# A change to a kernel

A Trainium2 kernel in Tile for eight cores. Each change is traced through the code before it is run; then its result is given, and at the end why.

## The inputs

From the reference program:

~~~python
D_MODEL = 1024
BATCH = 1
SEQ = 1024
DEPTH = 1
D_MIX = D_MODEL
RET_WIDTH = D_MIX // 2
RET_HEADS = 4
RET_HEAD_DIM = RET_WIDTH // RET_HEADS
RET_CHUNK = 128
ROPE_BASE = 10000.0
SSM_WIDTH = D_MIX - RET_WIDTH
SSM_GROUP = 16
SSM_GROUPS = SSM_WIDTH // SSM_GROUP
SSM_STATE = 64
DT_MIN = 1e-3
DT_MAX = 1e-1
D_FF = 4 * D_MODEL
NORM_EPS = 1e-6
IN_COLS = 4 * RET_WIDTH + SSM_WIDTH
kernel_name = "hymba_retnet_s5_sandwich_block"
_first_inputs = setup_float32
~~~

The reference program's inputs, by name, type and shape, before any split over the cores:

~~~text
x: bfloat16 [1, 1024, 1024]
norm_mix_pre: bfloat16 [1, 1024]
norm_mix_post: bfloat16 [1, 1024]
w_in: bfloat16 [1, 1024, 2560]
ret_gn_gain: bfloat16 [1, 512]
ssm_lambda_re: bfloat16 [1, 32, 64]
ssm_lambda_im: bfloat16 [1, 32, 64]
ssm_log_dt: bfloat16 [1, 32]
ssm_b_re: bfloat16 [1, 32, 64, 16]
ssm_b_im: bfloat16 [1, 32, 64, 16]
ssm_c_re: bfloat16 [1, 32, 16, 64]
ssm_c_im: bfloat16 [1, 32, 16, 64]
ssm_d: bfloat16 [1, 512]
w_glu: bfloat16 [1, 512, 1024]
w_out: bfloat16 [1, 1024, 1024]
norm_mlp_pre: bfloat16 [1, 1024]
norm_mlp_post: bfloat16 [1, 1024]
w_ff1: bfloat16 [1, 1024, 4096]
w_ff2: bfloat16 [1, 4096, 1024]
~~~

## The kernel

This version passes the check below. Parts that the changes do not touch are left out, as marked.

~~~python
import math
import ml_dtypes
import numpy as np
from concourse import bass, mybir
from concourse.masks import make_identity
from concourse.kernels.custom_comms.operand import DstId, remote_transfer
from concourse.libnrt import (
    TRN2_NUM_CORES_PER_NODE,
    PhysicalAddress,
    get_dma_mask_from_physical,
    logical_to_physical_core_id,
)
NODE = TRN2_NUM_CORES_PER_NODE
G8 = [list(range(8))]
BF = mybir.dt.bfloat16
F32 = mybir.dt.float32
ALU = mybir.AluOpType
ACTF = mybir.ActivationFunctionType
EPS = 1e-6
H = 4
NB = 64
NM = 9 + NB + 1
TWO_PI = 2.0 * math.pi
SIN_PI = 3.1415925
MAGIC = 12582912.0
QUAD = ("core_b", "hbm")
HP = ((0, 2), (2, 4), (4, 8))
GLUF = 2.0
# ... lines 29 to 63 left out
def _shared_constants():
    p = np.arange(128)
    mean4 = (p[:, None] % 32 == p[None, :] % 32) / 1024.0
    sel = p[:, None] % 32 == np.arange(32)[None, :]
    return np.concatenate([mean4, sel], axis=1).astype(np.float32)
def _arms(tc):
    for arm in tc.SwitchCoreId([mybir.EngineType.Pool], n=2 * NODE):
        rank = arm.logical % 8
        base = arm.logical - rank
        phys = [
            logical_to_physical_core_id(base + r, arm.node_id_4 & 1, trn_type="TRN2")
            for r in range(8)
        ]
        yield arm, rank, phys
def _masks(me, targets, per):
    taken, out = 0, []
    for t in targets:
        free = get_dma_mask_from_physical(me, t) & ~taken
        mine = [e for e in range(16) if free >> e & 1][:per]
        assert len(mine) == per
        m = sum(1 << e for e in mine)
        taken |= m
        out.append(m)
    return out
def _send(tcc, me, targets, per, sem, srcs, dsts):
    masks = _masks(me, targets, per)
    tr = []
    for t, m, s, d in zip(targets, masks, srcs, dsts):
        pa = PhysicalAddress.from_phys(t)
        tr.append(remote_transfer(dst_ids=[DstId(rid=pa.rid, pnc=pa.pnc)], dma_engine_mask=m,
                                  remote_sem=sem.sem, src=s, dst=d))
    tcc.remote_dma_fused(tr)
def kernel(tc, ins, outs):
    nc = tc.nc
    V, S, P, T = nc.vector, nc.scalar, nc.gpsimd, nc.tensor
# ... lines 99 to 104 left out
    with tc.sbuf_pool(name="main", bufs=1) as mp:
        pse = tc.psum_pool(name="ps", bufs=1)
        psp, nbank = pse.__enter__(), 4
        ep = tc.sbuf_pool(name="early", bufs=1)
        sb = ep.__enter__()
        def st(shape, dt, name):
            return sb.tile(shape, dt, name=name)
        def mt_(shape, dt, name):
            return mp.tile(shape, dt, name=name)
        def ps(shape, dt, name):
            return psp.tile(shape, dt, name=name, tag="bank", bufs=nbank)
        def bank4(name):
            return psp.tile([128, 4, 512], F32, name=name, tag="quad", bufs=1)
        def dep(dma, gate):
            tc.add_manual_dep(dma.ins, gate.ins.name, mybir.DependencyInfo(mybir.DependencyClass.Sync, mybir.DependencyReason.DATA))
# ... lines 120 to 130 left out
        S.activation(out=dum[:, 0:1], in_=zero1[:], func=ACTF.Exp)
# ... lines 132 to 134 left out
        S.dma_start(out=par[:, 0], in_=ins["ssm_lambda_re"][0].rearrange("(a b) p -> (b p) a", b=2))
        S.dma_start(out=par[:, 1], in_=ins["ssm_lambda_im"][0].rearrange("(a b) p -> (b p) a", b=2))
        pida = nc.scalar.partition_id()
        jqa = pida % 4
        identf = mt_([128, 128], F32, "identf")
        make_identity(nc, identf[:])
        identf = identf[:]
        ident = mt_([128, 128], BF, "ident")
        V.tensor_copy(out=ident[:], in_=identf)
# ... lines 144 to 148 left out
        wsrc = ins["w_in"][0].rearrange("(kt p) (b h c) -> p kt b h c", p=128, b=5, h=4)
        def wslice(b, jq):
            return wsrc[:, :, b, bass.ds(jq, 1), :].rearrange("p k h c -> p k (h c)")
        wu = st([128, 8, 128], BF, "wu")
        wkv = st([128, 2, 8, 128], BF, "wkv")
# ... lines 154 to 156 left out
        P.dma_start(out=gr[:, 0], in_=ins["norm_mix_pre"][0].rearrange("(k p) -> k p", p=128))
        P.dma_start(out=gr[:, 1], in_=ins["norm_mlp_pre"][0].rearrange("(k p) -> k p", p=128))
        mtt = st([128, NM], F32, "mtt")
        P.iota(mtt[:, 0:9], pattern=[[1, 9]], base=0, channel_multiplier=0, allow_small_or_imprecise_dtypes=True)
        mt = mtt[:]
        S.dma_start(out=mtt[:, 9:NM], in_=multc[bass.ds(pida // 4, 1)].rearrange("q p n -> (q p) n"))
        bri = st([128, 2, 4, 16], BF, "bri")
        P.dma_start(out=bri[:, 0], in_=ins["ssm_b_re"][0].rearrange("(a b) p c -> (b p) a c", b=2))
        P.dma_start(out=bri[:, 1], in_=ins["ssm_b_im"][0].rearrange("(a b) p c -> (b p) a c", b=2))
        cn = st([128, 2, 2, 64], BF, "cn")
        P.dma_start(out=cn[:, 0, 0], in_=ins["ssm_c_re"][0].rearrange("g c p -> (g c) p"))
        P.dma_start(out=cn[:, 1, 0], in_=ins["ssm_c_im"][0].rearrange("g c p -> (g c) p"))
# ... lines 169 to 171 left out
        cct = mt_([128, 140], F32, "cct")
# ... lines 173 to 175 left out
        wqg = st([128, 2, 8, 128], BF, "wqg")
# ... lines 177 to 182 left out
        wo = mt_([128, 8, 1024], BF, "wo")
        w1 = mt_([128, 8, 1024], BF, "w1")
        def rows(t, name, q):
            return nc.sync.dma_start(out=t[:, 2 * q:2 * q + 2], in_=ins[name][0, 256 * q:256 * q + 256].rearrange("(k p) c -> p k c", p=128))
        rows(wg, "w_glu", 0)
# ... lines 188 to 192 left out
        gpl = mt_([128, 256], BF, "gpl")
        gsrc = ins["norm_mlp_post"][0].rearrange("(b f) -> b f", b=4).unsqueeze(1).to_broadcast([4, 32, 256])
        nc.sync.dma_start(out=gpl[:], in_=gsrc)
        rows(wo, "w_out", 0)
        def warmup(n, wps=None):
            wps = ps([128, 512], F32, "wps")[:] if wps is None else wps
            for _ in range(n):
                T.matmul(wps, lhsT=ones[:], rhs=warm[:], start=True, stop=True)
        warmup(6)
        Bx = st([128, 2, 8, 128], BF, "Bx")
# ... lines 203 to 207 left out
        inb = mt_([128, 128], F32, "inb")
        P.memset(inb[:], 0.0)
        ins0 = mt_([128, 8], F32, "ins0")
        P.memset(ins0[:], 0.0)
        W = st([128, 2, 4, NB + 1], F32, "W")
        P.memset(W[:, :, :, 0], 0.0)
        mean4 = shct[:, 0:128]
        msg = st([128, 128], F32, "msg")
        msgs = st([128, 8], F32, "msgs")
        ym = mt_([128, 2, 4, 128], BF, "ym")
        hA = [mt_([128, 4, k1 - k0, 128], BF, "hA%d" % k0) for k0, k1 in HP]
        pr = mt_([128, 4, 4, 256], BF, "pr")
        fin = mt_([128, 4, 2, 4, 256], BF, "fin")
        x1l = mt_([128, 4, 256], BF, "x1l")
        e4l = mt_([128, 4], F32, "e4l")
        ccx = tc.collective(replica_groups=G8, sems=17,
                            shared_outs=[inb[:], ins0[:], ym[:], *[t[:] for t in hA], pr[:], fin[:], x1l[:], e4l[:]])
        cc = ccx.__enter__()
        s_mss, s_msr, s_yr, s_ys, s_x1, *s_rest = cc.sems
        s_h, s_part, s_fin = s_rest[:3], s_rest[3:8], s_rest[8:]
        gT_ps = ps([128, 2, 8], BF, "gT_ps")
        for q in range(2):
            T.transpose(out=gT_ps[:, q], in_=gr[:, q], identity=ident[0:8, 0:8])
        gT = mt_([128, 2, 8], F32, "gT")
        V.tensor_copy(out=gT[:], in_=gT_ps[:])
        xg = st([128, 8, 512], BF, "xg")
        def gain(k):
            if k not in (0, 2, 4):
                S.activation(out=xg[:, k], in_=xT[:, k], func=ACTF.Copy, scale=gT[:, 0, k:k + 1])
            else:
                V.tensor_scalar(out=xg[:, k], in0=xT[:, k], scalar1=gT[:, 0, k:k + 1], scalar2=None, op0=ALU.mult)
        dt = st([128, 4], F32, "dt")
        S.activation(out=dt[:], in_=par[:, 2], func=ACTF.Exp)
        gain(1)
        S.dma_start(out=wu[:], in_=wslice(4, jqa))
        gain(3)
        gain(0)
        pp = st([128, 16], F32, "pp")
        pa, pb, plr, pli = (pp[:, 4 * q:4 * q + 4] for q in range(4))
        V.tensor_scalar(out=plr, in0=par[:, 0], scalar1=-1e-4, scalar2=None, op0=ALU.min)
        V.tensor_copy(out=pli, in_=par[:, 1])
        V.tensor_tensor(out=pa, in0=plr, in1=dt[:], op=ALU.mult)
        V.scalar_tensor_tensor(out=pb, in0=pli, scalar=1.0 / TWO_PI, in1=dt[:], op0=ALU.mult, op1=ALU.mult)
        ea = st([128, 4, 9], F32, "ea")
        V.tensor_tensor(out=ea[:], in0=pa.unsqueeze(2).to_broadcast([128, 4, 9]), in1=mt[:, 0:9].unsqueeze(1).to_broadcast([128, 4, 9]), op=ALU.mult)
        S.activation(out=ea[:], in_=ea[:], func=ACTF.Exp)
        S.activation(out=dum[:, 1:2], in_=ea[:, 0, 0:1], func=ACTF.Sin)
        gram = bank4("gram")
        for kh in range(2):
            for n in range(4):
                for k in range(4 * kh, 4 * kh + 4):
                    xn = xT[:, k, 128 * n:128 * n + 128]
                    T.matmul(gram[:, n, 0:128], lhsT=xn, rhs=xn, start=(k == 0), stop=(k == 7))
            warmup(3)
        f = st([128, 4, 4], F32, "f")
        P.tensor_tensor(out=f[:, 0], in0=plr, in1=plr, op=ALU.mult)
        P.tensor_tensor(out=f[:, 1], in0=pli, in1=pli, op=ALU.mult)
        P.tensor_tensor(out=f[:, 0], in0=f[:, 0], in1=f[:, 1], op=ALU.add)
        D0 = st([128, 2, 4, NB + 1], F32, "D0")
        P.memset(D0[:], 0.0)
        def wrap_ops(t, k, act=False):
            turns = [
                lambda: S.activation(out=k, in_=t, func=ACTF.Copy, bias=MAGIC),
                lambda: S.activation(out=k, in_=k, func=ACTF.Copy, bias=-MAGIC),
            ] if act else [
                lambda: V.tensor_scalar(out=k, in0=t, scalar1=MAGIC, scalar2=MAGIC, op0=ALU.add, op1=ALU.subtract),
            ]
            return turns + [lambda: V.tensor_tensor(out=t, in0=t, in1=k, op=ALU.subtract)]
        def table_ops(m0, m1, name):
            n = m1 - m0
            th = st([128, 4, n], F32, "th" + name)
            thk = st([128, 4, n], F32, "thk" + name)
            sn = st([128, 4, n], F32, "sn" + name)
            cs = st([128, 4, n], F32, "cs" + name)
            ops = [lambda: (P if name == "b" else V).tensor_tensor(out=th[:], in0=pb.unsqueeze(2).to_broadcast([128, 4, n]),
                                                                   in1=mt[:, m0:m1].unsqueeze(1).to_broadcast([128, 4, n]), op=ALU.mult)]
            ops += wrap_ops(th[:], thk[:], act=(name == "b"))
            def sines():
                S.activation(out=cs[:], in_=th[:], func=ACTF.Sin, scale=SIN_PI)
                S.activation(out=sn[:], in_=th[:], func=ACTF.Sin, scale=2 * SIN_PI)
            def cos0():
                if name == "b":
                    S.activation(out=cs[:], in_=cs[:], func=ACTF.Square)
                else:
                    V.tensor_tensor(out=cs[:], in0=cs[:], in1=cs[:], op=ALU.mult)
            def cos1():
                V.tensor_scalar(out=cs[:], in0=cs[:], scalar1=-2.0, scalar2=1.0, op0=ALU.mult, op1=ALU.add)
# ... lines 295 to 298 left out
        csb, snb, opsb, sinesb, cosb0, cosb1 = table_ops(9, NM, "b")
# ... lines 300 to 302 left out
        V.reciprocal(out=f[:, 1], in_=f[:, 0])
        ops9[1]()
        ops9[2]()
        sines9()
        lp = st([128, 3, 4, 9], F32, "lp")
        P.tensor_tensor(out=f[:, 2], in0=plr, in1=f[:, 1], op=ALU.mult)
        P.tensor_tensor(out=f[:, 3], in0=pli, in1=f[:, 1], op=ALU.mult)
        ib = st([128, 4, 4, 16], F32, "ib")
        irb = f[:, 2].unsqueeze(2).to_broadcast([128, 4, 16])
        iib = f[:, 3].unsqueeze(2).to_broadcast([128, 4, 16])
        P.tensor_tensor(out=ib[:, 0], in0=bri[:, 0], in1=irb, op=ALU.mult)
        P.tensor_tensor(out=ib[:, 2], in0=bri[:, 1], in1=iib, op=ALU.mult)
        P.tensor_tensor(out=ib[:, 1], in0=bri[:, 1], in1=irb, op=ALU.mult)
        P.tensor_tensor(out=ib[:, 3], in0=bri[:, 0], in1=iib, op=ALU.mult)
        P.tensor_tensor(out=ib[:, 0], in0=ib[:, 0], in1=ib[:, 2], op=ALU.add)
        P.tensor_tensor(out=ib[:, 1], in0=ib[:, 1], in1=ib[:, 3], op=ALU.subtract)
        opsb[0]()
        for k in (2, 4, 5, 7, 6):
            gain(k)
        for ri in range(2):
            S.copy(out=cn[:, ri, 1], in_=cn[:, ri, 0])
        cos90()
        V.tensor_tensor(out=lp[:, 1], in0=ea[:], in1=sn9[:], op=ALU.mult)
        cos91()
        V.tensor_tensor(out=lp[:, 0], in0=ea[:], in1=cs9[:], op=ALU.mult)
        dk = st([128, 2, 4, 8], F32, "dk")
        V.tensor_tensor(out=dk[:], in0=lp[:, 0:2, :, 1:9], in1=lp[:, 0:2, :, 0:8], op=ALU.subtract)
        def kb(t, n, k0=0):
            return t[:, :, k0:k0 + n].rearrange("p g k -> p k g").unsqueeze(3).to_broadcast([128, n, 4, 16])
        def cb(t, n):
            return t.unsqueeze(1).to_broadcast([128, n, 4, 16])
        bt = st([128, 4, 8, 4, 16], F32, "bt")
        P.tensor_tensor(out=bt[:, 0], in0=kb(dk[:, 0], 8), in1=cb(ib[:, 0], 8), op=ALU.mult)
        ssn = st([128, 4], F32, "ssn")
        gj = st([128, 128], BF, "gj")
        rn = st([128, 4], F32, "rn")
        for n in range(4):
            V.tensor_tensor_reduce(out=gj[:], in0=gram[:, n, 0:128], in1=identf, scale=1.0 / 1024, scalar=EPS, op0=ALU.mult, op1=ALU.add,
                                   accum_out=ssn[:, n:n + 1])
        P.tensor_tensor(out=rn[:], in0=ssn[:], in1=nhalf[:], op=ALU.pow)
        opsb[1]()
        opsb[2]()
        S.copy(out=D0[:, :, :, 1:NB + 1], in_=ea[:, :, 8:9].unsqueeze(1).to_broadcast([128, 2, 4, NB]))
        V.tensor_tensor(out=bt[:, 1], in0=kb(dk[:, 1], 8), in1=cb(ib[:, 1], 8), op=ALU.mult)
        P.tensor_tensor(out=bt[:, 2], in0=kb(dk[:, 0], 8), in1=cb(ib[:, 1], 8), op=ALU.mult)
        V.tensor_tensor(out=bt[:, 3], in0=kb(dk[:, 1], 8), in1=cb(ib[:, 0], 8), op=ALU.mult)
# ... lines 349 to 354 left out
            V.tensor_tensor(out=Bv[sl, 0, :, :, h2, :], in0=bt[sl, 0], in1=bt[sl, 1], op=ALU.subtract)
        for h2 in range(2):
            (P if h2 else V).tensor_tensor(out=Bv[slice(64 * h2, 64 * h2 + 64), 1, :, :, h2, :], in0=bt[slice(64 * h2, 64 * h2 + 64), 2], in1=bt[slice(64 * h2, 64 * h2 + 64), 3], op=ALU.add)
        pu = [ps([128, 128], F32, "pu")[:] for _ in range(4)]
        un = st([128, 4, 128], BF, "un")
        for k in range(8):
            for n in range(4):
                T.matmul(pu[n], lhsT=xg[:, k, 128 * n:128 * n + 128], rhs=wu[:, k], start=(k == 0), stop=(k == 7))
        hs = [slice(64 * h2, 64 * h2 + 64) for h2 in range(2)]
        for n in range(4):
            S.activation(out=un[:, n], in_=pu[n], func=ACTF.Copy, scale=rn[:, n:n + 1])
        def proj(dst, w, ns):
            for n in ns:
                for k in range(8):
                    T.matmul(dst[:, n], lhsT=xg[:, k, 128 * n:128 * n + 128], rhs=w[:, k], start=(k == 0), stop=(k == 7))
        uT_ps = ps([128, 4, 128], BF, "uT_ps")
        for n in range(4):
            T.transpose(out=uT_ps[:, n], in_=un[:, n], identity=ident[:])
        uT = st([128, 512], BF, "uT")
        S.copy(out=uT[:], in_=uT_ps[:].rearrange("p a b -> p (a b)"))
        BT = st([128, 2, 8, 128], BF, "BT")
        pvq = bank4("pvq")
        u3 = uT[:].rearrange("p (n t) -> p n t", t=8)
        def bt_part(ri):
            bp = [ps([128, 4, 128], BF, "bp") for _ in range(2)]
            for k in range(8):
                T.transpose(out=bp[k // 4][:, k % 4], in_=Bx[:, ri, k], identity=ident[:])
            V.tensor_copy(out=BT[:, ri, 0:4], in_=bp[0][:])
            if ri:
                V.tensor_copy(out=BT[:, ri, 4:8], in_=bp[1][:])
            else:
                S.copy(out=BT[:, ri, 4:8], in_=bp[1][:])
        def pv_part(ri):
            for t in range(8):
                for g in range(4):
                    sl = slice(32 * g, 32 * g + 32)
                    T.matmul(pvq[:, g, NB * ri:NB * ri + NB], lhsT=BT[sl, ri, 7 - t], rhs=u3[sl, :, t], start=(t == 0), stop=(t == 7),
                             tile_position=(32 * g, 0))
        xkv = st([128, 4, 2, 64], BF, "xkv")
        vn = st([128, 4, 128], BF, "vn")
        vz = st([128, 4, 128], BF, "vz")
        kr = st([128, 4, 2, 64], BF, "kr")
        ta = st([128, 4, 2, 64], BF, "ta")
        tb_ = st([128, 4, 2, 64], BF, "tb_")
        def rotate(src, dst):
            V.tensor_tensor(out=ta[:], in0=src[:], in1=rope[:, :, 0:1].to_broadcast([128, 4, 2, 64]), op=ALU.mult)
            V.tensor_tensor(out=tb_[:], in0=src[:], in1=rope[:, :, 1:2].to_broadcast([128, 4, 2, 64]), op=ALU.mult)
            V.tensor_tensor(out=dst[:, :, 0], in0=ta[:, :, 0], in1=tb_[:, :, 1], op=ALU.subtract)
            V.tensor_tensor(out=dst[:, :, 1], in0=ta[:, :, 1], in1=tb_[:, :, 0], op=ALU.add)
        def flip(src, dst):
            fl = ps([128, 4, 128], BF, "fl")
            for n in range(4):
                T.transpose(out=fl[:, n], in_=src[:, n].rearrange("p a c -> p (a c)"), identity=ident[:])
            S.copy(out=dst[:], in_=fl[:])
        xq = st([128, 4, 2, 64], BF, "xq")
        qr = st([128, 4, 2, 64], BF, "qr")
        sg = st([128, 4, 128], BF, "sg")
        qT = st([128, 4, 128], BF, "qT")
        kT = st([128, 4, 128], BF, "kT")
        bt_part(0)
        ct_ps = ps([128, 2, 128], BF, "ct_ps")
        for ri in range(2):
            T.transpose(out=ct_ps[:, ri], in_=cn[:, ri].rearrange("p d s -> p (d s)"), identity=ident[:])
        opsb[3]()
        bt_part(1)
        sinesb()
        cosb0()
        cosb1()
        cst = st([128, 2, 4, 16], F32, "cst")
        for h2 in range(2):
            for ri in range(2):
                S.copy(out=cst[hs[h2], ri], in_=ct_ps[hs[h2], ri].rearrange("p (g b c) -> p g b c", g=4, b=2)[:, :, h2, :])
        for h2 in range(2):
            for ri in range(2):
                S.activation(out=Cx[hs[h2], ri, 0, :, 16 * h2:16 * h2 + 16], in_=cst[hs[h2], ri], func=ACTF.Copy, scale=1.0 - 2 * ri)
        rzz = st([128, 4], F32, "rzz")
        P.tensor_tensor(out=rz[:], in0=rn[:], in1=rn[:], op=ALU.mult)
        P.tensor_tensor(out=rzz[:], in0=rz[:], in1=cct[:, 128:132], op=ALU.mult)
        ctm = st([128, 4, 8, 4, 16], F32, "ctm")
        P.tensor_scalar(out=lp[:, 2], in0=lp[:, 1], scalar1=-1.0, scalar2=None, op0=ALU.mult)
        P.tensor_tensor(out=ctm[:, 0], in0=kb(lp[:, 0], 8, 1), in1=cb(cst[:, 0], 8), op=ALU.mult)
        P.tensor_tensor(out=ctm[:, 1], in0=kb(lp[:, 1], 8, 1), in1=cb(cst[:, 1], 8), op=ALU.mult)
        P.tensor_tensor(out=ctm[:, 2], in0=kb(lp[:, 2], 8, 1), in1=cb(cst[:, 0], 8), op=ALU.mult)
        P.tensor_tensor(out=ctm[:, 3], in0=kb(lp[:, 0], 8, 1), in1=cb(cst[:, 1], 8), op=ALU.mult)
        def cx_part(ri, h2):
            P.tensor_tensor(out=Cx[hs[h2], ri, 1:9, :, 16 * h2:16 * h2 + 16], in0=ctm[hs[h2], 2 * ri], in1=ctm[hs[h2], 2 * ri + 1], op=ALU.subtract)
        cx_part(0, 0)
        pk = ps([128, 4, 128], F32, "pk")
        pv_part(0)
        proj(pk, wkv[:, 0], (0,))
        pv_part(1)
        pv = pvq[:, :, 0:2 * NB].rearrange("p g (r n) -> p r g n", r=2)
        proj(pk, wkv[:, 0], (1, 2, 3))
        S.copy(out=xkv[:].rearrange("p n a c -> p n (a c)"), in_=pk[:])
        S.activation(out=dum[:, 0:1], in_=xkv[:, 0, 0, 0:1], func=ACTF.Gelu_apprx_tanh)
        m1 = sb.tile([128, 2, 4, NB], F32, name="m1", tag="A1")
        m2 = sb.tile([128, 2, 4, NB], F32, name="m2", tag="A2")
# ... lines 452 to 455 left out
        V.tensor_tensor(out=W[:, 0, :, 1:], in0=m1[:, 0], in1=m2[:, 1], op=ALU.add)
        V.tensor_tensor(out=W[:, 1, :, 1:], in0=m1[:, 1], in1=m2[:, 0], op=ALU.subtract)
        Z = st([128, 2, 4, NB + 1], F32, "Z")
        def scan():
            V.tensor_tensor_scan(out=Z[:].rearrange("p a b c -> p (a b c)"), data0=D0[:].rearrange("p a b c -> p (a b c)"),
                                 data1=W[:].rearrange("p a b c -> p (a b c)"), initial=0.0, op0=ALU.mult, op1=ALU.add)
        scan()
        V.tensor_copy(out=msgs[:].rearrange("p (a b) -> p a b", a=2), in_=Z[:, :, :, NB])
        for arm, rank, phys in _arms(tc):
            if rank < 4:
                _send(cc, phys[rank], [phys[rank + 4]], 8, s_mss, [msgs[:]], [ins0[:]])
            else:
                cc.wait_inc(s_mss, 8, acquire=[ins0[:]])
        for ri in range(2):
            for h2 in range(2):
# ... lines 471 to 474 left out
        S.copy(out=xq[:].rearrange("p n a c -> p n (a c)"), in_=pq[:])
# ... lines 476 to 481 left out
                             tile_position=(0, 32 * g))
        S.copy(out=Kb[:], in_=kp[:])
        pvv = ps([128, 4, 128], F32, "pvv")
        proj(pvv, wkv[:, 1], (0, 1, 2, 3))
        for n in range(4):
            S.activation(out=vz[:, n], in_=pvv[:, n], func=ACTF.Copy, scale=rzz[:, n:n + 1])
        rotate(xkv, kr)
        flip(kr, kT)
        rotate(xq, qr)
        flip(qr, qT)
        for n in range(4):
            S.activation(out=vn[:, n], in_=pvv[:, n], func=ACTF.Copy, scale=rz[:, n:n + 1])
        q2 = bank4("q2")
        pg = q2[:, 0].rearrange("p (n c) -> p n c", n=4)
        proj(pg, wqg[:, 1], (0,))
        sT_ps = ps([128, 4, 128], F32, "sT_ps")
        for n in range(4):
            T.matmul(sT_ps[:, n], lhsT=kT[:, n], rhs=qT[:, n], start=True, stop=True)
        sS = ps([128, 4, 128], F32, "sS")
        for n in range(4):
            for m in range(n + 1):
                T.matmul(sS[:, n], lhsT=kr[:, m].rearrange("p a c -> p (a c)"), rhs=vz[:, m], start=(m == 0), stop=(m == n))
        proj(pg, wqg[:, 1], (1,))
        V.scalar_tensor_tensor(out=Kb[:, 0], in0=shct[:, 128:160], scalar=dsk[:], in1=Kb[:, 0], op0=ALU.mult, op1=ALU.add)
        V.tensor_copy(out=W[:, :, :, 0], in_=ins0[:].rearrange("p (a b) -> p a b", a=2))
        scan()
        gate = V.tensor_copy(out=msg[:], in_=sS[:, 3])
        for arm, rank, phys in _arms(tc):
            if rank < 4:
                _send(cc, phys[rank], [phys[rank + 4]], 8, s_msr, [msg[:]], [inb[:]])
            else:
                cc.wait_inc(s_msr, 8, acquire=[inb[:]])
        for q in range(1, 4):
            d = rows(wo, "w_out", q)
            if q == 1:
                dep(d, gate)
        Rb = st([128, 3, 128], BF, "Rb")
        Ri = st([128, 4, 128], BF, "Ri")
        for n in range(3):
            S.activation(out=Rb[:, n], in_=sS[:, n], func=ACTF.Copy, scale=cct[:, 137 + n:138 + n])
        for n in range(4):
            S.activation(out=Ri[:, n], in_=inb[:], func=ACTF.Copy, scale=cct[:, 133 + n:134 + n])
        pY = ps([128, NB, 8], F32, "pY")
        for l in range(8):
            for g in range(4):
                sl = slice(32 * g, 32 * g + 32)
                T.matmul(pY[sl, :, l:8], lhsT=Kb[sl, l], rhs=u3[sl, :, 0:8 - l], start=(l == 0), stop=False, tile_position=(32 * g, 32 * g))
        sT = st([128, 4, 128], BF, "sT")
        d1 = sb.tile([128, 2, 4, NB], F32, name="d1", tag="A1")
        d2 = sb.tile([128, 2, 4, NB], F32, name="d2", tag="A2")
        sbt = st([128, 2, 4, NB], BF, "sbt")
        P.tensor_tensor(out=d2[:, 1], in0=snb[:, :, 0:NB], in1=Z[:, 1, :, 0:NB], op=ALU.mult)
        rh = st([128, 4], F32, "rh")
        rg = st([128, 4], F32, "rg")
        P.tensor_scalar(out=rh[:], in0=rn[:], scalar1=0.5, scalar2=None, op0=ALU.mult)
        P.tensor_tensor(out=rq[:], in0=rn[:], in1=cct[:, 132:133].to_broadcast([128, 4]), op=ALU.mult)
        P.tensor_tensor(out=rq2[:], in0=rq[:], in1=rq[:], op=ALU.mult)
        P.tensor_tensor(out=rg[:], in0=rq[:], in1=rh[:], op=ALU.mult)
        V.tensor_tensor(out=d1[:], in0=csb[:, :, 0:NB].unsqueeze(1).to_broadcast([128, 2, 4, NB]), in1=Z[:, :, :, 0:NB], op=ALU.mult)
        V.tensor_tensor(out=d2[:, 0], in0=snb[:, :, 0:NB], in1=Z[:, 0, :, 0:NB], op=ALU.mult)
        V.tensor_tensor(out=sT[:], in0=sT_ps[:], in1=cct[:, 0:128].unsqueeze(1).to_broadcast([128, 4, 128]), op=ALU.mult)
        V.tensor_tensor(out=sbt[:, 1], in0=d1[:, 1], in1=d2[:, 0], op=ALU.add)
        V.tensor_tensor(out=sbt[:, 0], in0=d1[:, 0], in1=d2[:, 1], op=ALU.subtract)
        for t in range(8):
            for ri in range(2):
                for g in range(4):
                    T.matmul(pY[32 * g:32 * g + 32, :, t], lhsT=Cx[:, ri, t + 1, g], rhs=sbt[:, ri, g], start=False,
                             stop=(t == 7 and ri == 1), tile_position=(0, 32 * g))
        proj(pg, wqg[:, 1], (2,))
        yp = ps([128, 4, 128], F32, "yp")
        for n in range(4):
            T.matmul(yp[:, n], lhsT=sT[:, n], rhs=vn[:, n], start=True, stop=False)
            if n:
                T.matmul(yp[:, n], lhsT=qT[:, n], rhs=Rb[:, n - 1], start=False, stop=False)
            T.matmul(yp[:, n], lhsT=qT[:, n], rhs=Ri[:, n], start=False, stop=True)
        proj(pg, wqg[:, 1], (3,))
        ysT = st([128, 4, 128], BF, "ysT")
        gate = S.activation(out=ysT[:].rearrange("p a b -> p (a b)"), in_=pY[:].rearrange("p n t -> p (n t)"), func=ACTF.Gelu_apprx_tanh)
        th_ = st([128, 4, 128], BF, "th_")
        for n in range(4):
            S.activation(out=th_[:, n], in_=pg[:, n], func=ACTF.Tanh, scale=rh[:, n:n + 1])
        for q in range(2):
            d = rows(w1, "w_ff1", q)
            if q == 0:
                dep(d, gate)
        for arm, rank, phys in _arms(tc):
            q, j = rank // 4, rank % 4
            _send(cc, phys[rank], phys[4 * q:4 * q + 4], 4, s_ys, [ysT[:, t] for t in range(4)], [ym[:, 1, j]] * 4)
        cc.wait_inc(s_ys, 16, acquire=[ym[:, 1]])
        bst = st([128, 4, 6], F32, "bst")
        mv = st([128, 4, 2], F32, "mv")
# ... lines 573 to 577 left out
        V.tensor_tensor(out=gs_[:], in0=mv[:, :, 1], in1=rq2[:], op=ALU.mult)
        V.tensor_scalar(out=gs_[:], in0=gs_[:], scalar1=EPS, scalar2=None, op0=ALU.add)
        P.tensor_tensor(out=gs_[:], in0=gs_[:], in1=nhalf[:], op=ALU.pow)
        V.scalar_tensor_tensor(out=sg[:], in0=th_[:], scalar=1.0, in1=pg[:], op0=ALU.add, op1=ALU.mult)
        V.tensor_tensor(out=sg[:], in0=sg[:], in1=gng[:].unsqueeze(1).to_broadcast([128, 4, 128]), op=ALU.mult)
        yn = st([128, 4, 128], BF, "yn")
        dg = st([128, 4, 128], BF, "dg")
        yrT_ps = q2[:, 1].rearrange("p (n c) -> p n c", n=4)
        for n in range(4):
            V.scalar_tensor_tensor(out=yn[:, n], in0=yp[:, n], scalar=mv[:, n, 0:1], in1=sg[:, n], op0=ALU.subtract, op1=ALU.mult)
        for n in range(4):
            V.tensor_scalar(out=dg[:, n], in0=ident[:], scalar1=gs_[:, n:n + 1], scalar2=rg[:, n:n + 1], op0=ALU.mult, op1=ALU.mult)
        yrT = st([128, 4, 128], BF, "yrT")
        warmup(6, q2[:, 2])
        pb_ = ps([128, 4, 128], F32, "pb_")
        tb = st([128, 4, 128], F32, "tb")
        pa_ = ps([128, 4, 128], F32, "pa_")
# ... lines 595 to 604 left out
        for n in range(4):
            T.matmul(yrT_ps[:, n], lhsT=yn[:, n], rhs=dg[:, n], start=True, stop=True)
        gate = S.activation(out=yrT[:], in_=yrT_ps[:], func=ACTF.Copy, scale=GLUF)
        for q in range(2, 4):
            d = rows(w1, "w_ff1", q)
            if q == 2:
                dep(d, gate)
        for arm, rank, phys in _arms(tc):
            q, j = rank // 4, rank % 4
            _send(cc, phys[rank], phys[4 * q:4 * q + 4], 4, s_yr, [yrT[:, t] for t in range(4)], [ym[:, 0, j]] * 4)
        cc.wait_inc(s_yr, 16, acquire=[ym[:, 0]])
        ep.__exit__(None, None, None)
        pse.__exit__(None, None, None)
        psl = tc.psum_pool(name="psl", bufs=1, reuse_waits="tile")
        psp, nbank = psl.__enter__(), 8
        lpool = tc.sbuf_pool(name="late", bufs=1, reuse_waits="tile")
        sb = lpool.__enter__()
        w2 = st([128, 8, 1024], BF, "w2")
# ... lines 623 to 634 left out
        S.activation(out=junk[:, 0], in_=mx[0][:], func=ACTF.Square, scale=1.0 / 32, accum_out=ss[:, 0:1])
        for h2 in range(2):
            S.activation(out=junk[:, 1, 0:256], in_=mx[1 + h2][:], func=ACTF.Square, scale=1.0 / 32, accum_out=ss[:, 1 + h2:2 + h2])
        V.scalar_tensor_tensor(out=ss[:, 0:1], in0=ss[:, 0:1], scalar=EPS * GLUF ** 2, in1=ss[:, 1:2], op0=ALU.add, op1=ALU.add)
        V.tensor_tensor(out=rm[:], in0=ss[:, 2:3], in1=ss[:, 0:1], op=ALU.add)
        P.tensor_tensor(out=rm[:], in0=rm[:], in1=nhalf[:, 0:1], op=ALU.pow)
# ... lines 641 to 645 left out
        def x1_part(h2):
            sl = slice(256 * h2, 256 * h2 + 256)
            V.scalar_tensor_tensor(out=mb[:, 0, sl], in0=mx[0][:, sl], scalar=rm[:], in1=gpost[:, sl], op0=ALU.mult, op1=ALU.mult)
            V.tensor_tensor(out=x1[:, sl], in0=mb[:, 0, sl], in1=xo[:, sl], op=ALU.add)
        def h_piece(pc):
# ... lines 651 to 660 left out
            for arm, rank, phys in _arms(tc):
                q, j = rank // 4, rank % 4
                _send(cc, phys[rank], phys[4 * q:4 * q + 4], 4, s_h[pc], [hT[:, k0:k1]] * 4, [hA[pc][:, j]] * 4)
            cc.wait_inc(s_h[pc], 16, acquire=[hA[pc][:]])
        x1_part(0)
        V.tensor_tensor(out=mb[:, 1], in0=mb[:, 1], in1=gpost[:, 512:1024], op=ALU.mult)
# ... lines 667 to 669 left out
        V.tensor_tensor(out=x1[:, 512:1024], in0=mb[:, 1], in1=xo[:, 512:1024], op=ALU.add)
# ... lines 671 to 697 left out
        for pc, (k0, k1) in enumerate(HP):
            for ft in range(8):
# ... lines 700 to 703 left out
                if k1 == 8:
                    rl = sb.tile([128, 512], F32, name="rl", tag="rl", bufs=3)
# ... lines 706 to 724 left out
        def exchange(t, hh):
            bs = (2 * hh, 2 * hh + 1)
            for arm, rank, phys in _arms(tc):
                q, j = rank // 4, rank % 4
                _send(cc, phys[rank], [phys[4 * q + r] for r in range(4) for _ in bs], 2, s_part[t],
                      [part[32 * r:32 * r + 32, t, 256 * b:256 * b + 256] for r in range(4) for b in bs],
                      [pr[32 * b:32 * b + 32, t, j] for _ in range(4) for b in bs])
            if hh:
                cc.wait_inc(s_part[t], 32, acquire=[pr[:, t]])
        fst = {}
        def total(t):
            s2 = sb.tile([128, 2], F32, name="s2", tag="s2", bufs=2)
            om = sb.tile([128, 256], F32, name="om", tag="om", bufs=2)
# ... lines 738 to 741 left out
            else:
                sq = sb.tile([128, 2, 256], F32, name="sq", tag="sq", bufs=2)
                sm = sb.tile([128, 256], F32, name="sm_", tag="sm_", bufs=2)
# ... lines 745 to 749 left out
        def scale(t):
            s2, om = fst[t]
            ms = ps([128, 1], F32, "ms")
            T.matmul(ms[:], lhsT=mean4, rhs=s2[:, 0:1], start=True, stop=True)
            V.tensor_tensor(out=s2[:, 1:2], in0=ms[:], in1=e4l[:, t:t + 1], op=ALU.add)
            P.tensor_tensor(out=s2[:, 1:2], in0=s2[:, 1:2], in1=nhalf[:, 0:1], op=ALU.pow)
        def finish(t):
            s2, om = fst[t]
            V.scalar_tensor_tensor(out=fo[:, t], in0=om[:], scalar=s2[:, 1:2], in1=x1l[:, t], op0=ALU.mult, op1=ALU.add)
        def deliver(t):
            for arm, rank, phys in _arms(tc):
                q, j = rank // 4, rank % 4
                if rank:
                    _send(cc, phys[rank], [phys[0]] * 4, 2, s_fin[t], [fo[32 * b:32 * b + 32, t] for b in range(4)],
                          [fin[32 * j:32 * j + 32, t, q, b] for b in range(4)])
            for b in range(4):
                if b % 2:
                    S.copy(out=fin[0:32, t, 0, b], in_=fo[32 * b:32 * b + 32, t])
                else:
                    V.tensor_copy(out=fin[0:32, t, 0, b], in_=fo[32 * b:32 * b + 32, t])
        def at6(t):
            def at(ft):
                if ft == 6:
                    scale(t)
            return at
# ... lines 775 to 805 left out
~~~

## The check

Each version is built for the chip and then run in the instruction-level simulator with its race detector on. The run must end, and the outputs must be finite and agree with the reference within bounds. A version can fail by a data race, a semaphore race, a deadlock, NaN or inf, wrong values, a read of memory that it has not written, or a refusal by the build. The simulator fills memory that was never written with NaN and refuses most reads of bytes that still belong to an earlier tile. Tile gives a tile its slot at its first write; tiles of one tag take their slots in the order in which the code first writes them, while other ready work may be reordered; a deadlock over slots is found when the kernel is built. The race detector takes semaphore waits and drains, with what follows from them, as order. Queue order serves between TensorE's matmuls and transposes, except in the row-tile case below; on another engine it does not order a compute instruction's write after an earlier compute instruction's read, whatever the distance. It also counts as data races, when nothing orders them, two engines on one PSUM bank and 32-partition quadrant, reads included; two matmuls from different row tiles of one tiling mode into one bank and quadrant; and two Pool instructions in which different Q7 cores both read or both write the same 16 partitions, the cores being counted from each operand's start partition. A wait on an engine's compute instruction covers its earlier compute instructions. Most reads of SBUF or PSUM bytes last written under another tensor's name are refused, padding included.

## Change 1, to the kernel above

~~~diff
--- before.py
+++ after.py
@@ -193,7 +193,6 @@
         gpl = mt_([128, 256], BF, "gpl")
         gsrc = ins["norm_mlp_post"][0].rearrange("(b f) -> b f", b=4).unsqueeze(1).to_broadcast([4, 32, 256])
         nc.sync.dma_start(out=gpl[:], in_=gsrc)
-        rows(wo, "w_out", 0)
         def warmup(n, wps=None):
             wps = ps([128, 512], F32, "wps")[:] if wps is None else wps
             for _ in range(n):
@@ -220,11 +219,6 @@
         fin = mt_([128, 4, 2, 4, 256], BF, "fin")
         x1l = mt_([128, 4, 256], BF, "x1l")
         e4l = mt_([128, 4], F32, "e4l")
-        ccx = tc.collective(replica_groups=G8, sems=17,
-                            shared_outs=[inb[:], ins0[:], ym[:], *[t[:] for t in hA], pr[:], fin[:], x1l[:], e4l[:]])
-        cc = ccx.__enter__()
-        s_mss, s_msr, s_yr, s_ys, s_x1, *s_rest = cc.sems
-        s_h, s_part, s_fin = s_rest[:3], s_rest[3:8], s_rest[8:]
         gT_ps = ps([128, 2, 8], BF, "gT_ps")
         for q in range(2):
             T.transpose(out=gT_ps[:, q], in_=gr[:, q], identity=ident[0:8, 0:8])
@@ -238,9 +232,8 @@
                 V.tensor_scalar(out=xg[:, k], in0=xT[:, k], scalar1=gT[:, 0, k:k + 1], scalar2=None, op0=ALU.mult)
         dt = st([128, 4], F32, "dt")
         S.activation(out=dt[:], in_=par[:, 2], func=ACTF.Exp)
+        S.dma_start(out=wu[:], in_=wslice(4, jqa))
         gain(1)
-        S.dma_start(out=wu[:], in_=wslice(4, jqa))
-        gain(3)
         gain(0)
         pp = st([128, 16], F32, "pp")
         pa, pb, plr, pli = (pp[:, 4 * q:4 * q + 4] for q in range(4))
@@ -252,13 +245,14 @@
         V.tensor_tensor(out=ea[:], in0=pa.unsqueeze(2).to_broadcast([128, 4, 9]), in1=mt[:, 0:9].unsqueeze(1).to_broadcast([128, 4, 9]), op=ALU.mult)
         S.activation(out=ea[:], in_=ea[:], func=ACTF.Exp)
         S.activation(out=dum[:, 1:2], in_=ea[:, 0, 0:1], func=ACTF.Sin)
-        gram = bank4("gram")
+        gram = [ps([128, 128], F32, "gram")[:] for _ in range(4)]
+        puq = bank4("puq")
         for kh in range(2):
             for n in range(4):
                 for k in range(4 * kh, 4 * kh + 4):
                     xn = xT[:, k, 128 * n:128 * n + 128]
-                    T.matmul(gram[:, n, 0:128], lhsT=xn, rhs=xn, start=(k == 0), stop=(k == 7))
-            warmup(3)
+                    T.matmul(gram[n], lhsT=xn, rhs=xn, start=(k == 0), stop=(k == 7))
+            warmup(3, puq[:, 0])
         f = st([128, 4, 4], F32, "f")
         P.tensor_tensor(out=f[:, 0], in0=plr, in1=plr, op=ALU.mult)
         P.tensor_tensor(out=f[:, 1], in0=pli, in1=pli, op=ALU.mult)
@@ -279,9 +273,14 @@
             thk = st([128, 4, n], F32, "thk" + name)
             sn = st([128, 4, n], F32, "sn" + name)
             cs = st([128, 4, n], F32, "cs" + name)
-            ops = [lambda: (P if name == "b" else V).tensor_tensor(out=th[:], in0=pb.unsqueeze(2).to_broadcast([128, 4, n]),
-                                                                   in1=mt[:, m0:m1].unsqueeze(1).to_broadcast([128, 4, n]), op=ALU.mult)]
-            ops += wrap_ops(th[:], thk[:], act=(name == "b"))
+            def angles():
+                if name == "b":
+                    for g in range(4):
+                        S.activation(out=th[:, g], in_=mt[:, m0:m1], func=ACTF.Copy, scale=pb[:, g:g + 1])
+                else:
+                    V.tensor_tensor(out=th[:], in0=pb.unsqueeze(2).to_broadcast([128, 4, n]),
+                                    in1=mt[:, m0:m1].unsqueeze(1).to_broadcast([128, 4, n]), op=ALU.mult)
+            ops = [angles] + wrap_ops(th[:], thk[:])
             def sines():
                 S.activation(out=cs[:], in_=th[:], func=ACTF.Sin, scale=SIN_PI)
                 S.activation(out=sn[:], in_=th[:], func=ACTF.Sin, scale=2 * SIN_PI)
@@ -304,6 +303,7 @@
         ops9[1]()
         ops9[2]()
         sines9()
+        gain(3)
         lp = st([128, 3, 4, 9], F32, "lp")
         P.tensor_tensor(out=f[:, 2], in0=plr, in1=f[:, 1], op=ALU.mult)
         P.tensor_tensor(out=f[:, 3], in0=pli, in1=f[:, 1], op=ALU.mult)
@@ -316,7 +316,6 @@
         P.tensor_tensor(out=ib[:, 3], in0=bri[:, 0], in1=iib, op=ALU.mult)
         P.tensor_tensor(out=ib[:, 0], in0=ib[:, 0], in1=ib[:, 2], op=ALU.add)
         P.tensor_tensor(out=ib[:, 1], in0=ib[:, 1], in1=ib[:, 3], op=ALU.subtract)
-        opsb[0]()
         for k in (2, 4, 5, 7, 6):
             gain(k)
         for ri in range(2):
@@ -337,12 +336,10 @@
         gj = st([128, 128], BF, "gj")
         rn = st([128, 4], F32, "rn")
         for n in range(4):
-            V.tensor_tensor_reduce(out=gj[:], in0=gram[:, n, 0:128], in1=identf, scale=1.0 / 1024, scalar=EPS, op0=ALU.mult, op1=ALU.add,
+            V.tensor_tensor_reduce(out=gj[:], in0=gram[n], in1=identf, scale=1.0 / 1024, scalar=EPS, op0=ALU.mult, op1=ALU.add,
                                    accum_out=ssn[:, n:n + 1])
         P.tensor_tensor(out=rn[:], in0=ssn[:], in1=nhalf[:], op=ALU.pow)
-        opsb[1]()
-        opsb[2]()
-        S.copy(out=D0[:, :, :, 1:NB + 1], in_=ea[:, :, 8:9].unsqueeze(1).to_broadcast([128, 2, 4, NB]))
+        opsb[0]()
         V.tensor_tensor(out=bt[:, 1], in0=kb(dk[:, 1], 8), in1=cb(ib[:, 1], 8), op=ALU.mult)
         P.tensor_tensor(out=bt[:, 2], in0=kb(dk[:, 0], 8), in1=cb(ib[:, 1], 8), op=ALU.mult)
         V.tensor_tensor(out=bt[:, 3], in0=kb(dk[:, 1], 8), in1=cb(ib[:, 0], 8), op=ALU.mult)
@@ -355,7 +352,12 @@
             V.tensor_tensor(out=Bv[sl, 0, :, :, h2, :], in0=bt[sl, 0], in1=bt[sl, 1], op=ALU.subtract)
         for h2 in range(2):
             (P if h2 else V).tensor_tensor(out=Bv[slice(64 * h2, 64 * h2 + 64), 1, :, :, h2, :], in0=bt[slice(64 * h2, 64 * h2 + 64), 2], in1=bt[slice(64 * h2, 64 * h2 + 64), 3], op=ALU.add)
-        pu = [ps([128, 128], F32, "pu")[:] for _ in range(4)]
+        ccx = tc.collective(replica_groups=G8, sems=17,
+                            shared_outs=[inb[:], ins0[:], ym[:], *[t[:] for t in hA], pr[:], fin[:], x1l[:], e4l[:]])
+        cc = ccx.__enter__()
+        s_mss, s_msr, s_yr, s_ys, s_x1, *s_rest = cc.sems
+        s_h, s_part, s_fin = s_rest[:3], s_rest[3:8], s_rest[8:]
+        pu = [puq[:, n, 0:128] for n in range(4)]
         un = st([128, 4, 128], BF, "un")
         for k in range(8):
             for n in range(4):
@@ -367,23 +369,9 @@
             for n in ns:
                 for k in range(8):
                     T.matmul(dst[:, n], lhsT=xg[:, k, 128 * n:128 * n + 128], rhs=w[:, k], start=(k == 0), stop=(k == 7))
-        uT_ps = ps([128, 4, 128], BF, "uT_ps")
-        for n in range(4):
-            T.transpose(out=uT_ps[:, n], in_=un[:, n], identity=ident[:])
+        BT = st([128, 2, 8, 128], BF, "BT")
         uT = st([128, 512], BF, "uT")
-        S.copy(out=uT[:], in_=uT_ps[:].rearrange("p a b -> p (a b)"))
-        BT = st([128, 2, 8, 128], BF, "BT")
-        pvq = bank4("pvq")
         u3 = uT[:].rearrange("p (n t) -> p n t", t=8)
-        def bt_part(ri):
-            bp = [ps([128, 4, 128], BF, "bp") for _ in range(2)]
-            for k in range(8):
-                T.transpose(out=bp[k // 4][:, k % 4], in_=Bx[:, ri, k], identity=ident[:])
-            V.tensor_copy(out=BT[:, ri, 0:4], in_=bp[0][:])
-            if ri:
-                V.tensor_copy(out=BT[:, ri, 4:8], in_=bp[1][:])
-            else:
-                S.copy(out=BT[:, ri, 4:8], in_=bp[1][:])
         def pv_part(ri):
             for t in range(8):
                 for g in range(4):
@@ -411,19 +399,32 @@
         sg = st([128, 4, 128], BF, "sg")
         qT = st([128, 4, 128], BF, "qT")
         kT = st([128, 4, 128], BF, "kT")
-        bt_part(0)
         ct_ps = ps([128, 2, 128], BF, "ct_ps")
         for ri in range(2):
             T.transpose(out=ct_ps[:, ri], in_=cn[:, ri].rearrange("p d s -> p (d s)"), identity=ident[:])
-        opsb[3]()
-        bt_part(1)
-        sinesb()
-        cosb0()
-        cosb1()
         cst = st([128, 2, 4, 16], F32, "cst")
         for h2 in range(2):
             for ri in range(2):
                 S.copy(out=cst[hs[h2], ri], in_=ct_ps[hs[h2], ri].rearrange("p (g b c) -> p g b c", g=4, b=2)[:, :, h2, :])
+        pk = ps([128, 4, 128], F32, "pk")
+        proj(pk, wkv[:, 0], (0, 1))
+        uT_ps = ps([128, 4, 128], BF, "uT_ps")
+        bp = [ps([128, 8, 128], BF, "bp") for _ in range(2)]
+        for k in range(8):
+            T.transpose(out=bp[0][:, k], in_=Bx[:, 0, k], identity=ident[:])
+        for n in range(4):
+            T.transpose(out=uT_ps[:, n], in_=un[:, n], identity=ident[:])
+        S.copy(out=uT[:], in_=uT_ps[:].rearrange("p a b -> p (a b)"))
+        for k in range(8):
+            T.transpose(out=bp[1][:, k], in_=Bx[:, 1, k], identity=ident[:])
+        opsb[1]()
+        opsb[2]()
+        V.tensor_copy(out=BT[:, 0], in_=bp[0][:])
+        S.copy(out=BT[:, 1], in_=bp[1][:])
+        sinesb()
+        cosb0()
+        cosb1()
+        S.copy(out=D0[:, :, :, 1:NB + 1], in_=ea[:, :, 8:9].unsqueeze(1).to_broadcast([128, 2, 4, NB]))
         for h2 in range(2):
             for ri in range(2):
                 S.activation(out=Cx[hs[h2], ri, 0, :, 16 * h2:16 * h2 + 16], in_=cst[hs[h2], ri], func=ACTF.Copy, scale=1.0 - 2 * ri)
@@ -439,12 +440,11 @@
         def cx_part(ri, h2):
             P.tensor_tensor(out=Cx[hs[h2], ri, 1:9, :, 16 * h2:16 * h2 + 16], in0=ctm[hs[h2], 2 * ri], in1=ctm[hs[h2], 2 * ri + 1], op=ALU.subtract)
         cx_part(0, 0)
-        pk = ps([128, 4, 128], F32, "pk")
+        pvq = bank4("pvq")
         pv_part(0)
-        proj(pk, wkv[:, 0], (0,))
         pv_part(1)
         pv = pvq[:, :, 0:2 * NB].rearrange("p g (r n) -> p r g n", r=2)
-        proj(pk, wkv[:, 0], (1, 2, 3))
+        proj(pk, wkv[:, 0], (2, 3))
         S.copy(out=xkv[:].rearrange("p n a c -> p n (a c)"), in_=pk[:])
         S.activation(out=dum[:, 0:1], in_=xkv[:, 0, 0, 0:1], func=ACTF.Gelu_apprx_tanh)
         m1 = sb.tile([128, 2, 4, NB], F32, name="m1", tag="A1")
@@ -482,55 +482,56 @@
                              tile_position=(0, 32 * g))
         S.copy(out=Kb[:], in_=kp[:])
         pvv = ps([128, 4, 128], F32, "pvv")
-        proj(pvv, wkv[:, 1], (0, 1, 2, 3))
-        for n in range(4):
-            S.activation(out=vz[:, n], in_=pvv[:, n], func=ACTF.Copy, scale=rzz[:, n:n + 1])
+        proj(pvv, wkv[:, 1], (0, 1, 2))
         rotate(xkv, kr)
         flip(kr, kT)
+        proj(pvv, wkv[:, 1], (3,))
+        for n in range(4):
+            S.activation(out=vz[:, n], in_=pvv[:, n], func=ACTF.Copy, scale=rzz[:, n:n + 1])
         rotate(xq, qr)
         flip(qr, qT)
         for n in range(4):
             S.activation(out=vn[:, n], in_=pvv[:, n], func=ACTF.Copy, scale=rz[:, n:n + 1])
-        q2 = bank4("q2")
-        pg = q2[:, 0].rearrange("p (n c) -> p n c", n=4)
-        proj(pg, wqg[:, 1], (0,))
-        sT_ps = ps([128, 4, 128], F32, "sT_ps")
-        for n in range(4):
-            T.matmul(sT_ps[:, n], lhsT=kT[:, n], rhs=qT[:, n], start=True, stop=True)
+        pse.__exit__(None, None, None)
+        psl = tc.psum_pool(name="psl", bufs=1, reuse_waits="tile")
+        psp, nbank = psl.__enter__(), 8
+        for _ in range(4):
+            ps([128, 512], F32, "skip")
         sS = ps([128, 4, 128], F32, "sS")
         for n in range(4):
             for m in range(n + 1):
                 T.matmul(sS[:, n], lhsT=kr[:, m].rearrange("p a c -> p (a c)"), rhs=vz[:, m], start=(m == 0), stop=(m == n))
-        proj(pg, wqg[:, 1], (1,))
+        sT_ps = ps([128, 4, 128], F32, "sT_ps")
+        for n in range(4):
+            T.matmul(sT_ps[:, n], lhsT=kT[:, n], rhs=qT[:, n], start=True, stop=True)
         V.scalar_tensor_tensor(out=Kb[:, 0], in0=shct[:, 128:160], scalar=dsk[:], in1=Kb[:, 0], op0=ALU.mult, op1=ALU.add)
-        V.tensor_copy(out=W[:, :, :, 0], in_=ins0[:].rearrange("p (a b) -> p a b", a=2))
+        gate = V.tensor_copy(out=W[:, :, :, 0], in_=ins0[:].rearrange("p (a b) -> p a b", a=2))
+        for q in (0, 2, 3):
+            d = rows(wo, "w_out", q)
+            if q == 0:
+                dep(d, gate)
         scan()
-        gate = V.tensor_copy(out=msg[:], in_=sS[:, 3])
+        S.copy(out=msg[:], in_=sS[:, 3])
+        d1 = sb.tile([128, 2, 4, NB], F32, name="d1", tag="A1")
+        d2 = sb.tile([128, 2, 4, NB], F32, name="d2", tag="A2")
+        sbt = st([128, 2, 4, NB], BF, "sbt")
+        P.tensor_tensor(out=d2[:, 1], in0=snb[:, :, 0:NB], in1=Z[:, 1, :, 0:NB], op=ALU.mult)
         for arm, rank, phys in _arms(tc):
             if rank < 4:
                 _send(cc, phys[rank], [phys[rank + 4]], 8, s_msr, [msg[:]], [inb[:]])
             else:
                 cc.wait_inc(s_msr, 8, acquire=[inb[:]])
-        for q in range(1, 4):
-            d = rows(wo, "w_out", q)
-            if q == 1:
-                dep(d, gate)
         Rb = st([128, 3, 128], BF, "Rb")
         Ri = st([128, 4, 128], BF, "Ri")
         for n in range(3):
             S.activation(out=Rb[:, n], in_=sS[:, n], func=ACTF.Copy, scale=cct[:, 137 + n:138 + n])
-        for n in range(4):
-            S.activation(out=Ri[:, n], in_=inb[:], func=ACTF.Copy, scale=cct[:, 133 + n:134 + n])
         pY = ps([128, NB, 8], F32, "pY")
         for l in range(8):
             for g in range(4):
                 sl = slice(32 * g, 32 * g + 32)
                 T.matmul(pY[sl, :, l:8], lhsT=Kb[sl, l], rhs=u3[sl, :, 0:8 - l], start=(l == 0), stop=False, tile_position=(32 * g, 32 * g))
-        sT = st([128, 4, 128], BF, "sT")
-        d1 = sb.tile([128, 2, 4, NB], F32, name="d1", tag="A1")
-        d2 = sb.tile([128, 2, 4, NB], F32, name="d2", tag="A2")
-        sbt = st([128, 2, 4, NB], BF, "sbt")
-        P.tensor_tensor(out=d2[:, 1], in0=snb[:, :, 0:NB], in1=Z[:, 1, :, 0:NB], op=ALU.mult)
+        pg = ps([128, 4, 128], F32, "pg")
+        proj(pg, wqg[:, 1], (0, 1))
         rh = st([128, 4], F32, "rh")
         rg = st([128, 4], F32, "rg")
         P.tensor_scalar(out=rh[:], in0=rn[:], scalar1=0.5, scalar2=None, op0=ALU.mult)
@@ -539,9 +540,10 @@
         P.tensor_tensor(out=rg[:], in0=rq[:], in1=rh[:], op=ALU.mult)
         V.tensor_tensor(out=d1[:], in0=csb[:, :, 0:NB].unsqueeze(1).to_broadcast([128, 2, 4, NB]), in1=Z[:, :, :, 0:NB], op=ALU.mult)
         V.tensor_tensor(out=d2[:, 0], in0=snb[:, :, 0:NB], in1=Z[:, 0, :, 0:NB], op=ALU.mult)
-        V.tensor_tensor(out=sT[:], in0=sT_ps[:], in1=cct[:, 0:128].unsqueeze(1).to_broadcast([128, 4, 128]), op=ALU.mult)
         V.tensor_tensor(out=sbt[:, 1], in0=d1[:, 1], in1=d2[:, 0], op=ALU.add)
         V.tensor_tensor(out=sbt[:, 0], in0=d1[:, 0], in1=d2[:, 1], op=ALU.subtract)
+        sT = st([128, 4, 128], BF, "sT")
+        V.tensor_tensor(out=sT[:], in0=sT_ps[:], in1=cct[:, 0:128].unsqueeze(1).to_broadcast([128, 4, 128]), op=ALU.mult)
         for t in range(8):
             for ri in range(2):
                 for g in range(4):
@@ -557,13 +559,14 @@
         proj(pg, wqg[:, 1], (3,))
         ysT = st([128, 4, 128], BF, "ysT")
         gate = S.activation(out=ysT[:].rearrange("p a b -> p (a b)"), in_=pY[:].rearrange("p n t -> p (n t)"), func=ACTF.Gelu_apprx_tanh)
+        for n in range(4):
+            S.activation(out=Ri[:, n], in_=inb[:], func=ACTF.Copy, scale=cct[:, 133 + n:134 + n])
         th_ = st([128, 4, 128], BF, "th_")
         for n in range(4):
             S.activation(out=th_[:, n], in_=pg[:, n], func=ACTF.Tanh, scale=rh[:, n:n + 1])
-        for q in range(2):
-            d = rows(w1, "w_ff1", q)
-            if q == 0:
-                dep(d, gate)
+        d = rows(wo, "w_out", 1)
+        dep(d, gate)
+        rows(w1, "w_ff1", 0)
         for arm, rank, phys in _arms(tc):
             q, j = rank // 4, rank % 4
             _send(cc, phys[rank], phys[4 * q:4 * q + 4], 4, s_ys, [ysT[:, t] for t in range(4)], [ym[:, 1, j]] * 4)
@@ -582,13 +585,13 @@
         V.tensor_tensor(out=sg[:], in0=sg[:], in1=gng[:].unsqueeze(1).to_broadcast([128, 4, 128]), op=ALU.mult)
         yn = st([128, 4, 128], BF, "yn")
         dg = st([128, 4, 128], BF, "dg")
-        yrT_ps = q2[:, 1].rearrange("p (n c) -> p n c", n=4)
+        yrT_ps = ps([128, 4, 128], F32, "yrT_ps")
         for n in range(4):
             V.scalar_tensor_tensor(out=yn[:, n], in0=yp[:, n], scalar=mv[:, n, 0:1], in1=sg[:, n], op0=ALU.subtract, op1=ALU.mult)
         for n in range(4):
             V.tensor_scalar(out=dg[:, n], in0=ident[:], scalar1=gs_[:, n:n + 1], scalar2=rg[:, n:n + 1], op0=ALU.mult, op1=ALU.mult)
         yrT = st([128, 4, 128], BF, "yrT")
-        warmup(6, q2[:, 2])
+        warmup(6)
         pb_ = ps([128, 4, 128], F32, "pb_")
         tb = st([128, 4, 128], F32, "tb")
         pa_ = ps([128, 4, 128], F32, "pa_")
@@ -605,18 +608,15 @@
         for n in range(4):
             T.matmul(yrT_ps[:, n], lhsT=yn[:, n], rhs=dg[:, n], start=True, stop=True)
         gate = S.activation(out=yrT[:], in_=yrT_ps[:], func=ACTF.Copy, scale=GLUF)
-        for q in range(2, 4):
+        for q in range(1, 4):
             d = rows(w1, "w_ff1", q)
-            if q == 2:
+            if q == 1:
                 dep(d, gate)
         for arm, rank, phys in _arms(tc):
             q, j = rank // 4, rank % 4
             _send(cc, phys[rank], phys[4 * q:4 * q + 4], 4, s_yr, [yrT[:, t] for t in range(4)], [ym[:, 0, j]] * 4)
         cc.wait_inc(s_yr, 16, acquire=[ym[:, 0]])
         ep.__exit__(None, None, None)
-        pse.__exit__(None, None, None)
-        psl = tc.psum_pool(name="psl", bufs=1, reuse_waits="tile")
-        psp, nbank = psl.__enter__(), 8
         lpool = tc.sbuf_pool(name="late", bufs=1, reuse_waits="tile")
         sb = lpool.__enter__()
         w2 = st([128, 8, 1024], BF, "w2")
~~~

### Trace

1. Hunks in diff order.
 - `rows(wo, "w_out", 0)` leaves the start of the sync queue.
 - `tc.collective(... sems=17 ...)` moves to just before `pu`.
 - The `wu` load goes ahead of `gain(1)`; `gain(3)` goes after `sines9()`.
 - `gram` becomes four "bank" tiles; new quad tile `puq`; `warmup(3, puq[:, 0])`.
 - `table_ops` for "b" forms its angles by four ScalarE copies; `opsb` shrinks to three turns.
 - The `D0` copy moves later; `pu` becomes views of `puq`.
 - `bt_part` is replaced by two `[128, 8, 128]` BF tiles `bp`; `ct_ps`, `cst`, `pk`, `uT_ps` change order; `pvq` moves down.
 - `pvv`, `vz` and flips are reordered; `pse` exits early and `psl` (8 banks, four "skip" tiles) opens before `sS`.
 - `msg` is copied by ScalarE; gates and rows of `wo` and `w1` move; `d1`, `d2`, `sbt` move up.
 - `Ri` moves from before `pY` to after the gelu; `pg` and `yrT_ps` become own tiles; `sT` moves down.

2. Collective entry. Is `cc` used earlier than its new place? The first printed use is `_send(cc, ... s_mss ...)` after `scan()`, far below. The memsets of `inb` and `ins0` still precede entry. The semaphore unpacking is unchanged: 5 named, then 3 + 5 + 4 = 12, total 17. Closed.

3. `gram`. Each tile is [128,128] F32, 512 bytes padded to a bank; tag "bank" has 4 slots. The early `wps` and `gT_ps` must be released first: `wps` has only matmuls, `gT_ps` is read by `V.tensor_copy(out=gT[:]...)`, both traced earlier. For n=0, kh=0 does k=0..3 with start at k=0, kh=1 does k=4..7 with stop at 7. The warmups between write `puq` bank 0, a different tile, so no `first_mm` hits an open group. `puq[:, 0]` is later restarted by `pu[0]` at k=0 in TensorE order. No fault.

4. Angles. `S.activation(out=th[:, g], in_=mt[:, m0:m1], func=ACTF.Copy, scale=pb[:, g:g + 1])`: output [128, 65], input [128, 65], the scale a [128,1] F32 pointer. ScalarE takes a per-partition scale. `ops` has angles plus two wrap turns; calls are `opsb[0]`, `[1]`, `[2]`, and the old `opsb[3]()` is removed. Is index 3 still touched in print? No. `ops9[1]`, `[2]` keep their meaning. Part of `table_ops` is left out.

5. Slots of "bank" in the middle. First-write order is `ct_ps`, `pk`, `bp[0]`, `uT_ps`, `bp[1]`. Four slots hold the first four; `bp[1]` needs one back. `ct_ps` is read by the four `S.copy(out=cst...)`, traced before, needing nothing from `bp[1]`. So no cycle. `bp` is 8*128*2 = 2048 bytes, one bank exactly. Both halves of `BT` are written before `pv_part(0)`.

6. `pvq` needs the quad slot of `puq`, whose readers are the four `un` activations, traced earlier. `pk` is written at n=0,1, then n=2,3; each group finishes before the next start clears the bits, so partial sums survive. `D0` is filled before `scan()`.

7. Flip and `vz`: `proj(pvv, ..., (3,))` precedes both `vz` and `vn`. Good.

8. Early `pse` exit. Which pse tiles are still read afterwards? `pvv` last in `vn`, the `fl` tiles in `flip`, `pk` in `xkv`, `pv` at `m1`/`m2`; `kp` and `pq` are copied earlier. All traced before the exit. The "skip" tiles are never written, so by the slot-at-first-write rule they occupy nothing to wait for. `q2` has no printed remaining reader. In `psl`, the order is `sS`, `sT_ps`, `pY`, `pg`, `yp`, then `yrT_ps`, `wps` and the pair `pb_`/`pa_`: nine at most on eight slots, and `sS`, `sT_ps`, `pY` are released by their evacuations. No cycle in print.

9. DMA rows. `wo` gets q = 0, 2, 3, then 1; `w1` gets 0, then 1, 2, 3: all four quarters each. The gates are V's copy of `W[:, :, :, 0]`, the gelu and the `yrT` copy, none of which needs those rows. `msg`: `S.copy` reads PSUM F32 into SBUF F32, legal; the send in arms rank < 4 follows it.

10. `d1`/`d2` up: tags A1/A2, bufs 1, so they reuse `m1`/`m2`, whose last readers are the two `W` ops above. `P.tensor_tensor(out=d2[:, 1] ...)` reads `Z` after the second `scan()`. Closed by order.

11. `Ri`. Who writes it before its first read? The removed lines were
 `for n in range(4): S.activation(out=Ri[:, n], in_=inb[:], ...)`
 just after `Rb`. They return only after `gate = S.activation(out=ysT...)`. Where is the reader? The `yp` loop: `T.matmul(yp[:, n], lhsT=qT[:, n], rhs=Ri[:, n], start=False, stop=True)`. The loop lies between `proj(pg, wqg[:, 1], (2,))` and `proj(pg, wqg[:, 1], (3,))`. The re-added lines follow `proj(pg, ..., (3,))`, the `ysT` tile and the gelu.

12. Could an unshown hunk line move the `yp` loop? The hunk at old 539 covers 539 to 547 (new 540 to 549); the next starts at old 557, new 559. The offset is +2 at both ends, so the nine lines old 548 to 556 are untouched: two of the `pY` matmul, `proj(pg, ..., (2,))`, `yp =`, `for n`, and the four lines of the `yp` body. The reader stays put.

13. Run it. n=0: matmul with `sT[:, 0]`, start; no `Rb`; then matmul with `Ri[:, 0]`. `Ri = st([128, 4, 128], BF, "Ri")` is a fresh tile with its own name; no instruction has written it. n=1 to n=3 read `Ri[:, 1..3]` likewise. Can reordering save it? Dependencies are taken from trace order, so the later activation is a write after the read and must follow the matmul. There is no loop that would carry an earlier value. The certain result is a read of bytes that `Ri` never received.

14. What form does it take? Slot assignment comes with the first write, so the read may be refused when the tile has no address, or the simulator meets unwritten or foreign bytes. Either is a read of memory not written for this tile. NaN in `yp` would only be downstream; a builder complaint is possible but its behaviour is not printed.

15. Remaining: `warmup(6)` opens a `wps` bank in `psl`, released with no reader; `yrT_ps` [128,4,128] F32 fills one bank, n = 0..3 with start and stop each. Sound.

16. Weighing. Everything else closes in print. The `Ri` fault is met on every schedule and every core, in the first trip of the `yp` loop, before any output exists. Forecast: the version fails by a read of never-written memory, with a build refusal or NaN as less likely labels for the same fault.

Verdict before the run: it reads memory that it has not written, or goes out of bounds (chance of passing: 3 in 100).

### Result

The version read memory that it had not written, or went out of bounds.

~~~text
concourse.bass_interp.WorkerFailure: Worker process crashed during simulation: 1 (exit code 1), 2 (exit code 1), 6 (exit code 1)
Worker 1 raised RuntimeError: Attempt to read data for sbuf tensor Ri_1269 (id: 99) accessed memory that's uninitialized
(The other workers' errors are in this exception's `raised`, and on stderr.)
~~~

## Trying a fix

Step 11 already found this fault. The message's `Ri_1269` (id 99), read uninitialized on worker 1, is `Ri`: its copies were moved behind the `yp` loop that reads it. A repair must write `Ri` before that loop; moving the gelu with it keeps the change's ScalarE order.

~~~diff
--- before.py
+++ after.py
@@ -551,4 +551,8 @@
                              stop=(t == 7 and ri == 1), tile_position=(0, 32 * g))
         proj(pg, wqg[:, 1], (2,))
+        ysT = st([128, 4, 128], BF, "ysT")
+        gate = S.activation(out=ysT[:].rearrange("p a b -> p (a b)"), in_=pY[:].rearrange("p n t -> p (n t)"), func=ACTF.Gelu_apprx_tanh)
+        for n in range(4):
+            S.activation(out=Ri[:, n], in_=inb[:], func=ACTF.Copy, scale=cct[:, 133 + n:134 + n])
         yp = ps([128, 4, 128], F32, "yp")
         for n in range(4):
@@ -558,8 +562,4 @@
             T.matmul(yp[:, n], lhsT=qT[:, n], rhs=Ri[:, n], start=False, stop=True)
         proj(pg, wqg[:, 1], (3,))
-        ysT = st([128, 4, 128], BF, "ysT")
-        gate = S.activation(out=ysT[:].rearrange("p a b -> p (a b)"), in_=pY[:].rearrange("p n t -> p (n t)"), func=ACTF.Gelu_apprx_tanh)
-        for n in range(4):
-            S.activation(out=Ri[:, n], in_=inb[:], func=ACTF.Copy, scale=cct[:, 133 + n:134 + n])
         th_ = st([128, 4, 128], BF, "th_")
         for n in range(4):
~~~

All four slices of `Ri` are now written before the `yp` loop reads them, so Tile orders each matmul after its copy. The gelu needs only `pY`, whose last matmul comes earlier, and `inb` needs only the earlier send, so no cycle arises. First writes of PSUM tiles keep their order and no tile is added. The remaining risk is a second fault that the crash hid, such as a race or a stale bank in the rearranged PSUM pools. Chance of passing: 77 in 100.

The patched version passed the check.

The run confirms that writing `Ri` ahead of the `yp` loop removes the fault and that none further shows in the check; the patched version was not run on a chip. The patch cures. It keeps the gelu before the copies, so the matmuls that read `Ri` also stand behind the gelu in ScalarE's order; the copies alone could have moved. The other hunks passed together, and none is proven alone.

## Why change 1 failed

The deciding rule is that a read depends only on writes traced before it; a later write becomes a write after that read. The order comes from the code, the refusal from the message. In the kernel before the change, the `Ri` loop stood just after the `Rb` loop, well before `yp`, and that place protected the read.

A chip would be harmed too (not run): by the code, the matmul would multiply `qT` by whatever bytes lie there and carry that into `yp`.

The trace in hindsight. The forecast was right, by the right cause. Step 11 decided it, with step 12 showing by hunk arithmetic (nine untouched lines, offset +2 at both ends) that the `yp` loop stays put.

Step 8 is false in part: "then `yrT_ps`, `wps`". The `warmup(6)` matmuls stand before the `yrT_ps` matmuls, so `wps` is first written before `yrT_ps`. The count of nine holds only for the tiles the step lists: `psl` stays open, and the printed `ms` tiles of `scale` come from it later, so "nine at most" is not the pool's total.

The first result settles step 14's doubt: the program was built and the simulator refused the read.

Step 4 rested partly on the left-out part of `table_ops`. Step 8 rested on left-out lines for the `m1`/`m2` reads and for where `pb_` and `pa_` are written. The patched version passed with those hunks in place, so no second fault showed.

To carry over. When a change moves the instructions that write a tile further down, find each reader of that tile, also in the lines the diff does not print, and use the hunk headers to confirm whether the reader now comes first.
